# A change to a kernel

A Trainium2 kernel in raw Bass. Each change is traced through the code before it is run; then its result is given, and at the end why.

## The inputs

From the reference program:

~~~python
D_MODEL = 1024
BATCH = 1
SEQ = 128
DEPTH = 1
DEC_BATCH = 1
DEC_SEQ = 2048
PAST_LEN = 128
GRID_W = 64
D_HYENA = 512
D_RET = 512
N_RET_HEADS = 4
RET_HEAD_DIM = D_RET // N_RET_HEADS
RET_CHUNK = 128
SHORT_CONV = 3
FILTER_EMB = 33
FILTER_HIDDEN = 64
N_EXPERTS = 16
EC_CAPACITY_FACTOR = 2
D_EXPERT = 1024
ROPE_BASE = 10000.0
EPS = 1e-6
IN_COLS = 3 * D_HYENA + 4 * D_RET + 2 * D_MODEL
kernel_name = "hybrid_hyena_retention_ec_dit_step"
F32 = jnp.float32
~~~

The reference program's inputs, by name, type and shape:

~~~text
x_prompt: float32 [1, 128, 1024]
x_sample: float32 [1, 2048, 1024]
state_ret_fwd: float32 [1, 1, 4, 128, 128]
state_ret_bwd: float32 [1, 1, 4, 128, 128]
c: float32 [1, 1024]
c_ctx: float32 [1024]
w_mod: float32 [1, 1024, 6144]
b_mod: float32 [1, 6144]
norm1_g: float32 [1, 1024]
w_in: float32 [1, 1024, 5632]
hy_conv_w: float32 [1, 3, 1536]
hy_conv_b: float32 [1, 1536]
hy_f_w1: float32 [1, 33, 64]
hy_f_b1: float32 [1, 64]
hy_f_freq: float32 [1, 64]
hy_f_w2: float32 [1, 64, 64]
hy_f_b2: float32 [1, 64]
hy_f_w3: float32 [1, 64, 1024]
hy_decay: float32 [1, 1024]
hy_bias: float32 [1, 512]
ret_decay_fwd: float32 [1, 4]
ret_decay_bwd: float32 [1, 4]
ret_gn_g: float32 [1, 512]
w_hy_o: float32 [1, 512, 1024]
w_ret_o: float32 [1, 512, 1024]
w_out: float32 [1, 1024, 1024]
norm2_g: float32 [1, 1024]
w_router: float32 [1, 1024, 16]
w_e_gate: float32 [1, 16, 1024, 1024]
w_e_up: float32 [1, 16, 1024, 1024]
w_e_down: float32 [1, 16, 1024, 1024]
norm_f_g: float32 [1024]
~~~

## The kernel

This version passes the check below. Parts that the changes do not touch are left out, as marked.

~~~python
import numpy as np
import concourse.bass as bass
from concourse import mybir
from contextlib import ExitStack
F32 = mybir.dt.float32
I32 = mybir.dt.int32
BF16 = mybir.dt.bfloat16
F32R = mybir.dt.float32r
ALU = mybir.AluOpType
ACT = mybir.ActivationFunctionType
AX = mybir.AxisListType
P = 128
DM = 1024
KT = DM // P
LAT, CTX = 2048, 128
NLAT = LAT // P
NT = NLAT + 1
TOK = LAT + CTX
# ... lines 19 to 21 left out
NE, CAP, CCAP = 16, 2 * LAT // 16, 2 * CTX // 16
# ... lines 23 to 29 left out
        self.sem = sem
        self.steps, self.k, self.next = list(steps), len(steps), 0
# ... lines 32 to 34 left out
    def at(self, rnd, step):
        return (rnd + 2) * self.k + self.steps.index(step) + 1
    def inc(self, step):
        assert self.steps[self.next % self.k] == step, (self.steps[self.next % self.k], step)
        self.next += 1
        return self.sem, 1
# ... lines 41 to 50 left out
def product(pe, out, lhs, rhs, start, stop):
    pe.matmul(out, lhs[0], rhs[0], start=start, stop=False)
    pe.matmul(out, lhs[0], rhs[1], start=False, stop=False)
    return pe.matmul(out, lhs[1], rhs[0], start=False, stop=stop)
def makers(nc, ctx, s, phase):
    sb = lambda n, sh, dt=F32: ctx.enter_context(nc.sbuf_tensor(f"{phase}_{n}", sh, dt))
    pb = lambda n, sh: ctx.enter_context(nc.psum_tensor(f"{phase}_{n}", sh, F32))
    def sem(n):
        s["own"].append(s["stack"].enter_context(nc.semaphore(f"{phase}_{n}")))
        return s["own"][-1]
# ... lines 61 to 64 left out
        for sem in each if isinstance(each, list) else [each]:
            sp.sem_inc(sem, HAD)
def retire(sp, s):
    for sem in s["last"]:
        sp.sem_clear(sem)
def take(v, k):
    return bass.ds(v, k)
# ... lines 72 to 80 left out
    ahead, behind = (32 * j + n2).ravel().astype(f8), (LAT - 32 * j - n2).ravel().astype(f8)
# ... lines 82 to 96 left out
    up = np.zeros((P, 2, P))
# ... lines 98 to 120 left out
    cc = np.concatenate([np.cos(ph), np.sin(ph)], 1)
# ... lines 122 to 126 left out
    pos = np.arange(LAT)
# ... lines 128 to 149 left out
        sb, pb, sem, counted = makers(nc, ctx, s, "filters")
# ... lines 151 to 274 left out
                    pe.wait_ge(ast.sem, ast.at(t, "hid"))
# ... lines 276 to 290 left out
                    pe.wait_ge(ast.sem, ast.at(N2 + h, "hid"))
# ... lines 292 to 418 left out
def layout(x):
# ... lines 420 to 439 left out
    o["state_f"] = c(x["state_ret_fwd"][0, 0].transpose(1, 0, 2).reshape(P, 512))
    o["state_b"] = c(x["state_ret_bwd"][0, 0].transpose(1, 0, 2).reshape(P, 512))
    o["w_hy_o"] = c(x["w_hy_o"][0].reshape(CB, P, DM).transpose(1, 0, 2))
    o["w_ret_o"] = c(x["w_ret_o"][0].reshape(CB, P, DM).transpose(1, 0, 2))
    o["w_out"] = c(x["w_out"][0].reshape(KT, P, DM).transpose(1, 0, 2))
# ... lines 445 to 453 stand in the diff
    return {
        "own": [], "last": [], "stack": ExitStack(), "last_stack": ExitStack(),
        "ident": sb("ident", [P, P]),
# ... lines 457 to 484 left out
def phase_tokens(nc, d, s):
    with ExitStack() as ctx:
        sb, pb, sem, counted = makers(nc, ctx, s, "tokens")
        wh = sb("w_high", [P, 4, KT, 512], F32R)
        wl = sb("w_low", [P, 4, KT, 512], F32R)
# ... lines 490 to 495 left out
        hh = sb("h_high", [P, 2, KT, P], F32R)
        hl = sb("h_low", [P, 2, KT, P], F32R)
# ... lines 498 to 509 left out
        raw = sb("raw", [P, 8])
# ... lines 511 to 518 left out
        ldw, ldc = [sem(f"ld_w{n}") for n in range(3)], sem("ld_c")
# ... lines 520 to 524 left out
        rld = [sem(f"ld_rope{h}") for h in range(2)]
# ... lines 526 to 625 left out
                    pe.wait_ge(AF.sem, AF.at(t, "high"))
                    pe.wait_ge(VF.sem, VF.at(t, "low"))
# ... lines 628 to 673 left out
                    act.wait_ge(PF.sem, PF.at(t - 1, "xT"))
# ... lines 675 to 681 left out
                    act.wait_ge(PF.sem, PF.at(t, "xT"))
                    act.wait_ge(hst, 16 * t + HAD)
                    act.wait_ge(VF.sem, VF.at(t - 1, "low"))
# ... lines 685 to 730 left out
                    v.wait_ge(PF.sem, PF.at(t, "xT"))
                    v.wait_ge(hst, 16 * t + HAD)
                    v.wait_ge(AF.sem, AF.at(t - 1, "high"))
# ... lines 734 to 736 left out
                    v.wait_ge(AF.sem, AF.at(t, "high"))
# ... lines 738 to 761 left out
                    v.wait_ge(VB.sem, VB.at(t, name + "s2"))
# ... lines 763 to 824 left out
        sb, pb, sem, counted = makers(nc, ctx, s, "hyin")
        hh = sb("hT_high", [P, KT, TOK], F32R)
        hl = sb("hT_low", [P, KT, TOK], F32R)
        raw = sb("w_hy", [P, KT, P])
        wh = sb("w_high", [P, 2, KT, P], F32R)
        wl = sb("w_low", [P, 2, KT, P], F32R)
# ... lines 831 to 852 left out
        AW, VW = (counted(f"{n}_w_hy", [f"w{m}" for m in range(3)]) for n in ("act", "dve"))
        ldc = sem("ld_hyc")
# ... lines 855 to 947 left out
                def split(i, m):
                    slot = (3 * i + m) % 2
                    act.wait_ge(wld, i * 48 + 16 * (m + 1))
                    act.wait_ge(PS.sem, PS.at(i, "z04") if m == 2 else PS.at(i - 1, zs[m + 1][4]))
                    act.activation(wh[:, slot].rearrange("p a b -> p (a b)"), raw[:].rearrange("p a b -> p (a b)"),
                                   ACT.Copy).then_inc(*AW.inc(f"w{m}"))
# ... lines 954 to 992 left out
                def split(i, m):
                    slot = (3 * i + m) % 2
                    v.wait_ge(AW.sem, AW.at(i, f"w{m}"))
                    flat = lambda a: a.rearrange("p a b -> p (a b)")
                    v.tensor_tensor(flat(wl[:, slot]), flat(raw[:]), flat(wh[:, slot]).bitcast(F32), ALU.subtract)\
                     .then_inc(*VW.inc(f"w{m}"))
# ... lines 999 to 1044 left out
        sb, pb, sem, counted = makers(nc, ctx, s, "spectrum")
# ... lines 1046 to 1054 left out
        pu = pb("pu", [P, 4, 512])
# ... lines 1056 to 1078 left out
                def load(t, m):
                    sp.dma_start(ks[:, m], pairs("kspec")[take(t, 1)]).then_inc(ld[m], 16)
                    sp.dma_start(us[:, m], pairs("uspec")[take(t, 1)]).then_inc(ld[m], 16)
                    sp.dma_start(tg[:, m], d["tg"][take(t, 1)]).then_inc(ld[m], 16)
# ... lines 1083 to 1112 left out
                def back(t, m):
                    pe.wait_ge(VS.sem, VS.at(t, "p"))
                    pe.wait_ge(AB.sem, AB.at(t - 2, "q"))
                    pe.matmul(pq[:, m % 2, :], tg[:, m, 320:448], a[:, m % 2, :], start=True, stop=True)\
                      .then_inc(*PB.inc("q"))
# ... lines 1118 to 1127 left out
                def back(t, m, k=None):
                    act.wait_ge(PB.sem, PB.at(t, "q"))
                    act.activation(q[:, m % 2, :], pq[:, m % 2, :], ACT.Copy).then_inc(*AB.inc("q"))
# ... lines 1131 to 1160 left out
        sb, pb, sem, counted = makers(nc, ctx, s, "hyout")
# ... lines 1162 to 1170 left out
        pr = sb("pr", [P, 4, 512])
        yc = sb("yc", [P, CB, P])
        py = pb("py", [P, 4, 512])
        pc = pb("pc", [P, 3, 512])
        ldc, stc = sem("ld_c4"), sem("st_c4")
# ... lines 1176 to 1188 left out
                def load(i, h):
                    sp.dma_start(q[:, h], d["qspec"][:, :, take(i * P, P)]).then_inc(ld[h], 16)
                    sp.dma_start(x2[:, h, :], d["x2"][take(i, 1), :, 0:LAT]).then_inc(ld[h], 16)
# ... lines 1192 to 1256 left out
        sb, pb, sem, counted = makers(nc, ctx, s, "retention")
# ... lines 1258 to 1268 left out
        raw = sb("raw5", [P, 8])
# ... lines 1270 to 1283 left out
        ldc = sem("ld_c5")
# ... lines 1285 to 1319 left out
                        sp.wait_ge(GB.sem, GB.at(r - SL, "sum"))
# ... lines 1321 to 1356 left out
                        pe.wait_ge(GB.sem, GB.at(r - 1, "sum"))
# ... lines 1358 to 1365 left out
                def turn(r, h):
                    pe.wait_ge(VB.sem, VB.at(r, "y"))
                    pe.wait_ge(AY.sem, AY.at(r - 2, "yT"))
                    for e in range(HEADS):
                        cut = slice(P * e, P * e + P)
                        mm = pe.transpose(pY[:, h, cut], y[:, h, cut], s["ident"][:])
                    mm.then_inc(*PY.inc("yT"))
# ... lines 1373 to 1402 left out
                def body(r, m, k):
                    h = m % 2
                    act.wait_ge(VB.sem, VB.at(r, "mv3"))
                    act.activation(rstd[:, h, :], mv[:, h, :, 1], ACT.Sqrt, bias=eps[:]).then_inc(*AB.inc("std"))
# ... lines 1407 to 1437 left out
                v.tensor_tensor(mask[:], mask[:], s["ident"][:].unsqueeze(1).broadcast_to([P, HEADS, P]), ALU.add)\
# ... lines 1439 to 1490 left out
                    g.wait_ge(GB.sem, GB.at(r - 1, "sum"))
# ... lines 1492 to 1507 left out
def phase_merge(nc, d, s):
    HC = KT // 2
    ROUNDS = 2 * len(SPANS)
    with ExitStack() as ctx:
        sb, pb, sem, counted = makers(nc, ctx, s, "merge")
        raw = sb("w_gates", [P, KT, 2, P])
        wh = sb("w_gates_high", [P, HC, KT, 2, P], F32R)
        wl = sb("w_gates_low", [P, HC, KT, 2, P], F32R)
        wy = sb("w_y", [P, HC, 2, CB, P])
        hT = sb("hT6", [P, KT, 512])
        hh = sb("hT_high", [P, KT, 512], F32R)
        hl = sb("hT_low", [P, KT, 512], F32R)
        y = sb("y6", [P, 2, 2, CB, 512])
        yc = sb("y_context", [P, 2, CB, CTX])
        gate = sb("gate", [P, 2, 2, 512])
        part = sb("part", [P, 2, 512])
        m = sb("m6", [P, 2, 512])
        pg = pb("pg", [P, 2, 2, 512])
        py = pb("py6", [P, 2, 2, 512])
        gld = sem("ld_gates")
# ... lines 1528 to 1534 left out
        AH = counted("act_split", [f"h{q}" for q in range(KT)])
# ... lines 1536 to 1696 left out
def phase_out(nc, d, s):
    LOOP = NLAT - 2
    with ExitStack() as ctx:
        sb, pb, sem, counted = makers(nc, ctx, s, "out")
        wh = sb("w_out_high", [P, KT, DM], F32R)
        wl = sb("w_out_low", [P, KT, DM], F32R)
        w = sb("w_out", [P, KT, DM])
        wr = sb("w_router", [P, KT, NE])
        gate = sb("gate1", [P, 2, DM])
# ... lines 1706 to 1723 left out
        pr = pb("pr", [P, NE])
# ... lines 1725 to 1739 left out
        with nc.Block() as block:
            @block.sync
            def _(sp):
                had(sp, xst, rst)
                def load(t, h, at):
                    sp.wait_ge(VF.sem, VF.at(t - 2, "low"))
                    sp.dma_start(mT[:, h], d["merged"][:, :, take(at, P)]).then_inc(mld[h], 16)
# ... lines 1747 to 1750 left out
                def stores(t, h, k, more):
                    at, ahead = (t * P, (t + 2) * P) if isinstance(t, int) else (sp.snap(t * P), sp.snap((t + 2) * P))
# ... lines 1753 to 1788 left out
            def _(pe):
# ... lines 1790 to 1793 left out
                    pe.wait_ge(AF.sem, AF.at(t, "high"))
                    pe.wait_ge(VF.sem, VF.at(t, "low"))
# ... lines 1796 to 1804 left out
                def turn(t, h):
                    pe.wait_ge(VB.sem, VB.at(t, "h2"))
                    pe.wait_ge(AB.sem, AB.at(t - 1, "hT"))
                    pe.wait_ge(VB.sem, VB.at(t - 1, "hT"))
                    for q in range(KT):
                        mm = pe.transpose(tp[:, P * q:P * q + P], row[:, h, P * q:P * q + P], s["ident"][:])
                    mm.then_inc(*PB.inc("hT"))
# ... lines 1812 to 1834 left out
            def _(act):
# ... lines 1836 to 1844 left out
                def back(t, h, k, more):
# ... lines 1846 to 1875 left out
            def _(v):
# ... lines 1877 to 1879 left out
                    v.wait_ge(AF.sem, AF.at(t, "high"))
# ... lines 1881 to 1894 left out
                def back(t, h, k, n, more):
# ... lines 1896 to 1929 left out
                for t in range(LOOP + 1, NT + 1):
                    if t < NT:
                        back(t, t % 2, t // 2, int(t == NLAT), t + 2 < NT)
# ... lines 1933 to 1949 stand in the diff
        cand = sb("cand", [P, 2], I32)
        bit = sb("bit", [P, 2], I32)
        cnt = sb("cnt", [P, 2])
        met = sb("met", [P, 2], I32)
        need = sb("need", [P, 2])
        pos = sb("pos", [P, 3, P])
        ends = sb("ends", [P, 2])
        below = sb("below", [P, NLAT, CAP], BF16)
        below_c = sb("below_c", [P, CCAP], BF16)
        ones = sb("ones", [P, 1], BF16)
        ids = sb("ids", [P, 2, 3], I32)
# ... lines 1961 to 1984 stand in the diff
        CG, CP = counted("pool_gather", ["carry"]), counted("pool_add", ["before", "added"])
        spare = sb("spare9", [P, 4])
        R0 = counted("dve_arrange", ["zero", "a0", "a1", "ac", "prob", "thr", "bit"])
        RB = counted("dve_bits", ["cand", "cl", "cc", "met", "bit", "thr"])
        R1 = counted("dve_slots", ["gl", "gc", "need", "tl", "tc", "s0", "s1", "e0", "e1", "lim", "k0", "k1",
# ... lines 1990 to 2010 stand in the diff
                for h in range(2):
# ... lines 2012 to 2017 stand in the diff
                for dst, src in ((seg, d["seg"]), (caps[:], d["caps"]), (slot[:], d["slot"])):
# ... lines 2019 to 2062 stand in the diff
                    pe.wait_ge(RB.sem, RB.at(i, "cc"))
                    pe.matmul(pi[:, 0:2], seg[:, 0:P], cnt[:], start=True, stop=True).then_inc(*QB.inc("sum"))
                for name, ready, half, src in (("above", "gc", 0, cnt), ("ahead", "e1", 1, ends), ("slots", "f1", 1, ends)):
                    pe.wait_ge(R1.sem, R1.at(0, ready))
                    pe.matmul(pi[:, 0:2], seg[:, P * half:P * half + P], src[:], start=True, stop=True)\
# ... lines 2068 to 2074 stand in the diff
                    pe.wait_ge(VM.sem, VM.at(e, "mc"))
                    pe.wait_ge(VI.sem, VI.at(e - 1, "i2"))
                    for half in range(2):
                        for n in range(NLAT):
# ... lines 2079 to 2143 stand in the diff
                AG.give(act)
# ... lines 2145 to 2181 stand in the diff
                for b in range(2):
# ... lines 2183 to 2189 stand in the diff
                v.wait_ge(ldc, 80)
                parts = lambda a, n: a[:, 0:2, :] if n == 0 else a[:, 2, :]
                with v.Fori(0, BITS, 1) as i:
                    v.wait_ge(RB.sem, RB.at(i - 1, "thr"))
                    v.tensor_tensor(cand[:], thr[:], bit[:], ALU.bitwise_or).then_inc(*RB.inc("cand"))
                    v.wait_ge(RB.sem, RB.at(i, "cand"))
                    for n, name in enumerate(("cl", "cc")):
                        v.tensor_scalar(parts(over, n), parts(prob, n), cand[:, n:n + 1].bitcast(F32), 0.0, ALU.is_ge,
                                        ALU.add, accum_out=cnt[:, n:n + 1]).then_inc(*RB.inc(name))
                    v.wait_ge(QB.sem, QB.at(i, "sum"))
# ... lines 2200 to 2223 left out
                v.wait_ge(Q1.sem, Q1.at(0, "ahead"))
# ... lines 2225 to 2230 left out
                v.tensor_tensor(tie[:], tie[:], over[:], ALU.add).then_inc(*R1.inc("sel"))
                done("sel")
                running(tie, "p", "f")
                v.wait_ge(Q1.sem, Q1.at(0, "slots"))
                v.tensor_copy(need[:], pi[:, 0:2]).then_inc(*R1.inc("off"))
                done("off")
                for n in range(2):
# ... lines 2238 to 2244 stand in the diff
                    g, b = n // 2, n % 2
                    v.tensor_scalar(below[:, n, :], slot[:], pos[:, b, take(e * 8 + g, 1)], None, ALU.is_ge)\
                     .then_inc(*VM.inc(f"m{n}"))
                def passed_context(e):
                    v.tensor_scalar(below_c[:], slot[:, 0:CCAP], pos[:, 2, take(e * 8, 1)], None, ALU.is_ge)\
                     .then_inc(*VM.inc("mc"))
                def numbers(e, h, k):
                    v.wait_ge(PI.sem, PI.at(e, "ids"))
                    if not (isinstance(k, int) and k == 0):
                        v.wait_ge(ga, e * 48 - 48)
# ... lines 2255 to 2315 stand in the diff
                g.memset(spare[:], 0.0).then_inc(pc, 1)
                g.wait_ge(pc, 1)
                CG.give(g)
                CP.give(g)
                def carry(steps, name, column):
                    g.tensor_tensor(spare[:, column:column + 1], spare[:, 0:1], spare[:, 0:1], ALU.add)\
                     .then_inc(*steps.inc(name))
# ... lines 2323 to 2329 stand in the diff
                        g.indirect_dma_start(xs[0:m, n, :], None, d["h2"],
                                             bass.IndirectOffsetOnAxis(ap=ids[0:m, h, n:n + 1], axis=0)).then_inc(ga, 16)
                gather(0, 0)
# ... lines 2333 to 2339 stand in the diff
                        g.indirect_dma_start(d["xacc"], bass.IndirectOffsetOnAxis(ap=sids[0:m, h, n:n + 1], axis=0),
                                             ye[0:m, n, :], None, compute_op=ALU.add).then_inc(sc[h], 16)
                    g.wait_ge(sc[h], 48 * (k + 1))
                    carry(CP, "added", 3)
                experts(g, body)
                for h in range(2):
                    g.wait_ge(sc[h], 48 * NE // 2)
def phase_final(nc, d, s):
    SL = 4
    with ExitStack() as ctx:
        sb, pb, sem, counted = makers(nc, ctx, s, "final")
# ... lines 2351 to 2356 left out
        ldc, cv = sem("ld_cf"), sem("consts_f")
# ... lines 2358 to 2366 left out
        with nc.Block() as block:
            @block.sync
            def _(sp):
                had(sp, st)
                def load(t, m):
                    sp.dma_start(x[:, m], d["xacc"][take(t * P, P), :]).then_inc(ld[m], 16)
# ... lines 2373 to 2393 left out
            def _(act):
                AS.give(act)
                act.wait_ge(cv, 1)
                def body(t, m, k):
                    act.wait_ge(ld[m], 16 * (k + 1))
                    act.wait_ge(VS.sem, VS.at(t - SL // 2, "y") if False else VS.at(t - 2, "y"))
                    act.activation(junk[:], x[:, m], ACT.Square, scale=DM ** -0.5, accum_out=rstd[:, m:m + 1])\
                       .then_inc(*AS.inc("sq"))
                    act.wait_ge(AS.sem, AS.at(t, "sq"))
                    act.activation(rstd[:, m:m + 1], rstd[:, m:m + 1], ACT.Sqrt, bias=eps[:]).then_inc(*AS.inc("std"))
                in_loop(act, body)
            @block.vector
            def _(v):
# ... lines 2407 to 2409 left out
                def body(t, m, k):
                    v.wait_ge(AS.sem, AS.at(t, "std"))
                    v.reciprocal(rstd[:, m:m + 1], rstd[:, m:m + 1]).then_inc(*VS.inc("rstd"))
                    v.wait_ge(st[m], 16 * k + HAD)
                    v.wait_ge(VS.sem, VS.at(t, "rstd"))
                    v.scalar_tensor_tensor(y[:, m], x[:, m], rstd[:, m:m + 1], gf[:], ALU.mult, ALU.mult)\
                     .then_inc(*VS.inc("y"))
# ... lines 2417 to 2450 left out
~~~

## The check

Each version is built for the chip and then run in the instruction-level simulator with its race detector on. The run must end, and the outputs must be finite and agree with the reference within bounds. A version can fail by a data race, a semaphore race, a deadlock, NaN or inf, wrong values, a read of memory that it has not written, or a refusal by the build. The simulator fills memory that was never written with NaN and refuses most reads of bytes that still belong to an earlier tile. The race detector takes semaphore waits and drains, with what follows from them, as order. Queue order serves between TensorE's matmuls and transposes, except in the row-tile case below; on another engine it does not order a compute instruction's write after an earlier compute instruction's read, whatever the distance. It also counts as data races, when nothing orders them, two engines on one PSUM bank and 32-partition quadrant, reads included; two matmuls from different row tiles of one tiling mode into one bank and quadrant; and two Pool instructions in which different Q7 cores both read or both write the same 16 partitions, the cores being counted from each operand's start partition. A wait on an engine's compute instruction covers its earlier compute instructions. Most reads of SBUF or PSUM bytes last written under another tensor's name are refused, padding included.

## Change 1, to the kernel above

~~~diff
--- before.py
+++ after.py
@@ -445,9 +445,10 @@
     o["norm2_g"] = c(x["norm2_g"])
     o["norm_f_g"] = c(x["norm_f_g"].reshape(1, DM))
     o["w_router"] = c(x["w_router"][0].reshape(KT, P, NE).transpose(1, 0, 2))
-    o["w_gate"] = c(x["w_e_gate"][0].reshape(NE, KT, P, 4, 256).transpose(0, 3, 2, 1, 4))
-    o["w_up"] = c(x["w_e_up"][0].reshape(NE, KT, P, 4, 256).transpose(0, 3, 2, 1, 4))
-    o["w_down"] = c(x["w_e_down"][0].reshape(NE, 4, 2, P, DM).transpose(0, 1, 3, 2, 4))
+    gate, up = (x[n][0].reshape(NE, KT, P, KT, P).transpose(0, 3, 2, 1, 4).reshape(NE, KT, P, DM)
+                for n in ("w_e_gate", "w_e_up"))
+    rows = {"g": gate, "u": up, "d": x["w_e_down"][0].reshape(NE, KT, P, DM)}
+    o["w_stream"] = c(np.stack([rows[n[0]][:, int(n[1])] for n in STREAM], 1).reshape(NE * NS, P, DM))
     return o
 def persistent(nc, ctx):
     sb = lambda n, sh, dt=F32: ctx.enter_context(nc.sbuf_tensor(n, sh, dt))
@@ -1933,17 +1934,17 @@
                     router(t - 1, (t - 1) % 2)
 SLOTS = CAP + CCAP
 GROUPS = [(0, P), (P, P), (CAP, CCAP)]
-CTX_LO = CAP + 2 * CCAP
-HID = CTX_LO + CCAP + CAP
+STREAM = ["g0", "u0"] + sum([[f"g{f}", f"u{f}", f"d{f - 1}"] for f in range(1, KT)], []) + [f"d{KT - 1}"]
+NS = len(STREAM)
+RING, STAGE = 12, 4
+CTX_HI, CTX_LO, CTX_W = 64, 64 + 2 * CCAP, 64 + P
 def phase_experts(nc, d, s):
     BITS = 30
     with ExitStack() as ctx:
         sb, pb, sem, counted = makers(nc, ctx, s, "experts")
-        wg = sb("wg", [P, 4, KT, 256])
-        wu = sb("wu", [P, 4, KT, 256])
-        wdh = sb("w_down_high", [P, 4, 2, DM], F32R)
-        wdl = sb("w_down_low", [P, 4, 2, DM], F32R)
-        raw = sb("w_down_row", [P, DM])
+        raw = sb("w_raw", [P, STAGE, DM])
+        wh = sb("w_high", [P, RING, DM], F32R)
+        wl = sb("w_low", [P, RING, DM], F32R)
         caps = sb("caps", [P, 2])
         slot = sb("slot", [P, CAP])
         thr = sb("thr", [P, 2], I32)
@@ -1961,24 +1962,24 @@
         sids = sb("sids", [P, 2, 3], I32)
         vals = sb("vals", [P, 2, 3])
         xs = sb("xg", [P, 3, ROW])
-        xT = sb("xT9", [P, KT, SLOTS])
+        xh = sb("xT_high", [P, 2, KT, SLOTS], F32R)
+        xl = sb("xT_low", [P, 2, KT, SLOTS], F32R)
         act_g = sb("act_g", [P, SLOTS])
         full = sb("full", [P, SLOTS])
-        hid = sb("hid", [P, KT, HID], F32R)
-        clow = sb("clow", [CCAP, 512])
+        hh = sb("hid_high", [P, 2, CAP], F32R)
+        hl = sb("hid_low", [P, 2, CAP], F32R)
+        hc = sb("hid_context", [P, 2, CTX_W + 64], F32R)
+        cc = sb("context_rows", [CCAP, 3, 512])
         ye = sb("ye", [P, 3, DM])
         arr, prob, over, tie, scan = (ye[:].rearrange("p a b -> p (a b)")[:, 3 * P * n:3 * P * n + 3 * P]
                                       .rearrange("p (a b) -> p a b", b=P) for n in range(5))
         seg = ye[:].rearrange("p a b -> p (a b)")[:, 15 * P:17 * P]
         gate2 = sb("gate2", [P, 2, DM])
-        pg = pb("pg9", [P, 2, 512])
-        pu = pb("pu9", [P, 2, 512])
-        px = pb("px9", [P, 2, 512])
-        pi = pb("pi9", [P, 512])
+        bank = pb("bank9", [P, 8, 512])
+        pg, pu, pd, pcx, px = bank[:, 0, :], bank[:, 1, :], bank[:, 2:6, :], bank[:, 6, :], bank[:, 7, :]
+        pr, pi = bank[:, 2:4, :], bank[:, 7, SLOTS:SLOTS + 4]
         ldc = sem("ld_c9")
-        gld = [sem(f"ld_g{j}") for j in range(4)]
-        uld = [sem(f"ld_u{j}") for j in range(4)]
-        rld = sem("ld_d")
+        rld = [sem(f"ld_raw{j}") for j in range(STAGE)]
         ga = sem("gather")
         sc = [sem(f"added{h}") for h in range(2)]
         pc = sem("pool_spare")
@@ -1990,21 +1991,21 @@
                                           "sel", "p0", "p1", "f0", "f1", "off", "q0", "q1", "pos", "ones"])
         QB = counted("pe_bits", ["sum"])
         Q1 = counted("pe_route", ["prob", "above", "ahead", "slots", "pos"])
-        PG = counted("pe_gu", [f"{n}{f}" for f in range(KT) for n in "gu"])
+        PW = counted("pe_stream", STREAM)
         PI = counted("pe_ids", ["ids"])
         PX = counted("pe_xT", [f"x{k}" for k in range(KT)])
-        PD = counted("pe_dn", [f"d{n}" for n in range(6)])
+        PD = counted("pe_dn", [f"d{n}" for n in range(4)])
+        AW, VW = counted("act_high", STREAM), counted("dve_low", STREAM)
         AG = counted("act_g", [f"g{f}" for f in range(KT)])
-        AX = counted("act_xT", [f"x{k}" for k in range(KT)])
-        VG = counted("dve_hid", [f"{n}{f}" for f in range(KT) for n in "mlh"])
-        AH = counted("act_hid", [f"h{f}" for f in range(KT)])
-        AW, VW = counted("act_wd", [f"w{f}" for f in range(KT)]), counted("dve_wd", [f"w{f}" for f in range(KT)])
-        AC, VC = counted("act_ctx", ["c0", "c1"]), counted("dve_ctx", ["sum0", "sum1"])
+        AX, VX = (counted(f"{n}_xT", [f"x{k}" for k in range(KT)]) for n in ("act", "dve"))
+        VG = counted("dve_hid", [f"{n}{f}" for f in range(KT) for n in "mlc"])
+        AH = counted("act_hid", [f"{n}{f}" for f in range(KT) for n in "hc"])
+        AC, VC = counted("act_ctx", ["c0", "c1", "c2"]), counted("dve_ctx", ["sum0", "sum1"])
         empty = sem("empty")
         VM = counted("dve_below", [f"m{n}" for n in range(NLAT)] + ["mc"])
         VI = counted("dve_ids", ["i0", "i2"])
-        VX = counted("dve_keep", ["s0", "s2", "v0", "v2"])
-        VD = counted("dve_dn", [f"d{n}" for n in range(6)])
+        VK = counted("dve_keep", ["s0", "s2", "v0", "v2"])
+        VD = counted("dve_dn", [f"d{n}" for n in range(4)] + ["c"])
         LOOP = NE - 2
         def experts(eng, body):
             with eng.Fori(0, LOOP // 2, 1) as i:
@@ -2012,6 +2013,10 @@
                     body(i * 2 + h, h, i, True, True)
             for e in range(LOOP, NE):
                 body(e, e % 2, e // 2, e + 1 < NE, e + 2 < NE)
+        def ahead(e, at):
+            return (e, at) if at < NS else (e + 1, at - NS)
+        def back(e, at):
+            return (e, STREAM[at]) if at >= 0 else (e - 1, STREAM[at + NS])
         with nc.Block() as block:
             @block.sync
             def _(sp):
@@ -2019,44 +2024,26 @@
                     sp.dma_start(dst, src).then_inc(ldc, 16)
                 for n in range(2):
                     sp.dma_start(gate2[:, n, :], d["mod"][n:n + 1, 5 * DM:6 * DM].partition_broadcast(P)).then_inc(ldc, 16)
-                def load_gate(e, j):
-                    sp.dma_start(wg[:, j], d["w_gate"][take(e, 1), j]).then_inc(gld[j], 16)
-                def load_up(e, j):
-                    sp.dma_start(wu[:, j], d["w_up"][take(e, 1), j]).then_inc(uld[j], 16)
-                follow = {2: (load_gate, 0), 3: (load_up, 0), 4: (load_gate, 1), 5: (load_up, 1)}
-                def loads(e, more):
-                    for f in range(KT):
-                        sp.wait_ge(VW.sem, VW.at(e, f"w{f - 1}") if f else VW.at(e - 1, f"w{KT - 1}"))
-                        sp.dma_start(raw[:].unsqueeze(1), d["w_down"][take(e, 1), f // 2, :, f % 2, :].rearrange("e p c -> p e c"))\
-                          .then_inc(rld, 16)
-                        if more and f in follow:
-                            load, j = follow[f]
-                            sp.wait_ge(PG.sem, PG.at(e, f"u{2 * j + 1}"))
-                            load(e + 1, j)
-                    if more:
-                        for j in range(4):
-                            for load in (load_gate, load_up):
-                                if (load, j) not in follow.values():
-                                    sp.wait_ge(PG.sem, PG.at(e, f"u{2 * j + 1}"))
-                                    load(e + 1, j)
-                sp.wait_ge(ldc, 80)
-                for j in range(4):
-                    load_gate(0, j)
-                    load_up(0, j)
-                with sp.Fori(0, NE - 1, 1) as e:
-                    loads(e, True)
-                loads(NE - 1, False)
-                sp.wait_ge(VW.sem, VW.at(NE - 1, f"w{KT - 1}"))
+                def loads(e):
+                    for at in range(NS):
+                        r, name = back(e, at - STAGE)
+                        sp.wait_ge(VW.sem, VW.at(r, name))
+                        sp.dma_start(raw[:, at % STAGE:at % STAGE + 1, :],
+                                     d["w_stream"][take(e * NS + at, 1)].rearrange("e p c -> p e c"))\
+                          .then_inc(rld[at % STAGE], 16)
+                with sp.Fori(0, NE, 1) as e:
+                    loads(e)
+                sp.wait_ge(VW.sem, VW.at(NE - 1, STREAM[-1]))
                 retire(sp, s)
             @block.tensor
             def _(pe):
-                for steps in (PG, PI, PX, PD):
+                for steps in (PW, PI, PX, PD):
                     steps.give(pe)
                 for steps in (QB, Q1):
                     steps.give(pe)
                 pe.wait_ge(R0.sem, R0.at(0, "ac"))
                 for n in range(3):
-                    mm = pe.transpose(px[:, 0, P * n:P * n + P], arr[:, n, :], s["ident"][:])
+                    mm = pe.transpose(pr[:, 0, P * n:P * n + P], arr[:, n, :], s["ident"][:])
                 mm.then_inc(*Q1.inc("prob"))
                 pe.wait_ge(ldc, 80)
                 with pe.Fori(0, BITS, 1) as i:
@@ -2068,7 +2055,7 @@
                       .then_inc(*Q1.inc(name))
                 pe.wait_ge(R1.sem, R1.at(0, "q1"))
                 for n in range(3):
-                    mm = pe.transpose(px[:, 1, P * n:P * n + P], scan[:, n, :], s["ident"][:])
+                    mm = pe.transpose(pr[:, 1, P * n:P * n + P], scan[:, n, :], s["ident"][:])
                 mm.then_inc(*Q1.inc("pos"))
                 pe.wait_ge(R1.sem, R1.at(0, "ones"))
                 def index(e):
@@ -2079,65 +2066,70 @@
                             pe.matmul(pi[:, half:half + 1], below[:, n, P * half:P * half + P], ones[:],
                                       start=(n == 0), stop=(n == NLAT - 1))
                     pe.matmul(pi[0:CCAP, 2:3], below_c[:], ones[:], start=True, stop=True).then_inc(*PI.inc("ids"))
-                def turn(e):
-                    pe.wait_ge(ga, e * 48 + 48)
+                def turn(q, to):
+                    for n, (at, m) in enumerate(GROUPS):
+                        mm = pe.transpose(to[:, at:at + m], xs[0:m, n, P * q:P * q + P], s["ident"][0:m, 0:m])
+                    mm.then_inc(*PX.inc(f"x{q}"))
+                def turn_next(e, q):
+                    if q == 0:
+                        pe.wait_ge(ga, e * 48 + 48)
+                    pe.wait_ge(VX.sem, VX.at(e, f"x{q - 1}") if q else VX.at(e - 1, f"x{KT - 1}"))
+                    turn(q, px)
+                def column(e, h, f, name, to):
+                    at = STREAM.index(f"{name}{f}")
+                    pe.wait_ge(VW.sem, VW.at(e, f"{name}{f}"))
+                    w = at % RING
                     for q in range(KT):
-                        pe.wait_ge(AX.sem, AX.at(e, f"x{q - 2}") if q >= 2 else AX.at(e - 1, f"x{q + KT - 2}"))
-                        if q < 2:
-                            pe.wait_ge(VD.sem, VD.at(e - 2, f"d{4 + q}"))
-                        for n, (at, m) in enumerate(GROUPS):
-                            mm = pe.transpose(px[:, q % 2, at:at + m], xs[0:m, n, P * q:P * q + P],
-                                              s["ident"][0:m, 0:m])
-                        mm.then_inc(*PX.inc(f"x{q}"))
-                def gate_up(e, h, k):
-                    for f in range(KT):
-                        j, c = f // 2, f % 2
-                        if c == 0:
-                            pe.wait_ge(gld[j], (k * 2 + h) * 16 + 16)
-                            pe.wait_ge(uld[j], (k * 2 + h) * 16 + 16)
-                        if f == 0:
-                            pe.wait_ge(AX.sem, AX.at(e, f"x{KT - 1}"))
-                        for w, p, name, steps in ((wg, pg, "g", AG), (wu, pu, "u", VG)):
-                            free = {"g": "g", "u": "m"}[name]
-                            pe.wait_ge(steps.sem, steps.at(e, f"{free}{f - 2}") if f >= 2 else
-                                       steps.at(e - 1, f"{free}{f + KT - 2}"))
-                            for q in range(KT):
-                                mm = pe.matmul(p[:, f % 2, 0:SLOTS], w[:, j, q, P * c:P * c + P], xT[:, q, :],
-                                               start=(q == 0), stop=(q == KT - 1))
-                            mm.then_inc(*PG.inc(f"{name}{f}"))
-                def down(e, h, k, more):
-                    pe.wait_ge(VW.sem, VW.at(e, f"w{KT - 1}"))
-                    pe.wait_ge(VG.sem, VG.at(e, f"h{KT - 1}"))
-                    for n in range(6):
-                        (at, m), c = GROUPS[n // 2], n % 2
-                        if n < 2 and more:
-                            pe.wait_ge(AX.sem, AX.at(e + 1, f"x{KT - 2 + n}"))
-                        if n >= 2:
-                            pe.wait_ge(VD.sem, VD.at(e, f"d{n - 2}"))
-                        elif not more:
-                            pe.wait_ge(VD.sem, VD.at(e - 1, f"d{4 + n}"))
-                        for f in range(KT):
-                            high, low = (x[:, f // 2, f % 2, 512 * c:512 * c + 512] for x in (wdh, wdl))
-                            first, last = f == 0, f == KT - 1
-                            if n < 4:
-                                rows = hid[:, f, at:at + m], hid[:, f, CTX_LO + CCAP + at:CTX_LO + CCAP + at + m]
-                                mm = product(pe, px[0:m, n % 2, :], rows, (high, low), first, last)
-                            else:
-                                rows = hid[:, f, CAP:CTX_LO + CCAP]
-                                pe.matmul(px[0:3 * CCAP, n % 2, :], rows, high, start=first, stop=False)
-                                mm = pe.matmul(px[0:3 * CCAP, n % 2, :], rows, low, start=False, stop=last)
-                        mm.then_inc(*PD.inc(f"d{n}"))
+                        cut = slice(P * q, P * q + P)
+                        mm = product(pe, to[:, 0:SLOTS], (wh[:, w, cut], wl[:, w, cut]), (xh[:, h, q, :], xl[:, h, q, :]),
+                                     q == 0, q == KT - 1)
+                    mm.then_inc(*PW.inc(f"{name}{f}"))
+                def down(e, f):
+                    w, j = STREAM.index(f"d{f}") % RING, f % 2
+                    first, last = f == 0, f == KT - 1
+                    pe.wait_ge(VW.sem, VW.at(e, f"d{f}"))
+                    pe.wait_ge(VG.sem, VG.at(e, f"c{f}"))
+                    for n in range(4):
+                        if first:
+                            pe.wait_ge(VD.sem, VD.at(e - 1, f"d{n}"))
+                        rows, cut = slice(P * (n // 2), P * (n // 2) + P), slice(512 * (n % 2), 512 * (n % 2) + 512)
+                        mm = product(pe, pd[:, n, :], (hh[:, j, rows], hl[:, j, rows]), (wh[:, w, cut], wl[:, w, cut]),
+                                     first, last)
+                        if last:
+                            mm.then_inc(*PD.inc(f"d{n}"))
+                    if first:
+                        pe.wait_ge(VC.sem, VC.at(e - 1, "sum0"))
+                        pe.wait_ge(AC.sem, AC.at(e - 1, "c2"))
+                    for c, at in enumerate((CTX_HI, 0)):
+                        cut = slice(512 * c, 512 * c + 512)
+                        pe.matmul(pcx, hc[:, j, at:at + P], wh[:, w, cut], start=first and c == 0, stop=False)
+                        mm = pe.matmul(pcx, hc[:, j, at:at + P], wl[:, w, cut], start=False, stop=last and c == 1)
+                    mm.then_inc(*PW.inc(f"d{f}"))
                 index(0)
-                turn(0)
+                pe.wait_ge(ga, 48)
+                for q in range(KT):
+                    turn(q, bank[:, q, :])
+                pe.wait_ge(VX.sem, VX.at(0, f"x{KT - 1}"))
                 index(1)
                 pe.wait_ge(empty, 1)
                 def body(e, h, k, one, two):
-                    gate_up(e, h, k)
+                    for f in range(KT):
+                        if f == 0:
+                            pe.wait_ge(VX.sem, VX.at(e, f"x{KT - 1}"))
+                        pe.wait_ge(AG.sem, AG.at(e, f"g{f - 1}") if f else AG.at(e - 1, f"g{KT - 1}"))
+                        column(e, h, f, "g", pg)
+                        if one and f >= KT // 2:
+                            turn_next(e + 1, 2 * f - KT)
+                        pe.wait_ge(VG.sem, VG.at(e, f"m{f - 1}") if f else VG.at(e - 1, f"m{KT - 1}"))
+                        column(e, h, f, "u", pu)
+                        if one and f >= KT // 2:
+                            turn_next(e + 1, 2 * f - KT + 1)
+                        if f:
+                            down(e, f - 1)
                     if two:
+                        pe.wait_ge(VX.sem, VX.at(e + 1, f"x{KT - 1}"))
                         index(e + 2)
-                    if one:
-                        turn(e + 1)
-                    down(e, h, k, one)
+                    down(e, KT - 1)
                 experts(pe, body)
             @block.scalar
             def _(act):
@@ -2145,37 +2137,57 @@
                 AX.give(act)
                 for steps in (AH, AW, AC):
                     steps.give(act)
-                def turned(e):
-                    act.wait_ge(PG.sem, PG.at(e - 1, f"u{KT - 1}"))
-                    for q in range(KT):
-                        act.wait_ge(PX.sem, PX.at(e, f"x{q}"))
-                        act.activation(xT[:, q, :], px[:, q % 2, 0:SLOTS], ACT.Copy).then_inc(*AX.inc(f"x{q}"))
-                turned(0)
+                def split(e, at, k6):
+                    name, r = STREAM[at], at % STAGE
+                    act.wait_ge(rld[r], k6 * 16 + 16 * (at // STAGE + 1))
+                    pe_round, freed = back(e, at - RING)
+                    act.wait_ge(PW.sem, PW.at(pe_round, freed))
+                    act.activation(wh[:, at % RING, :], raw[:, r, :], ACT.Copy).then_inc(*AW.inc(name))
+                def splits(e, f, more):
+                    for at in range(3 * f + 8, 3 * f + 11):
+                        if at < NS or more:
+                            r, to = ahead(e, at)
+                            yield r, to
+                def turned(e, h, q, src):
+                    act.wait_ge(PX.sem, PX.at(e, f"x{q}"))
+                    act.activation(xh[:, h, q, :], src[:, 0:SLOTS], ACT.Copy).then_inc(*AX.inc(f"x{q}"))
+                for at in range(8):
+                    split(0, at, 0)
+                for q in range(KT):
+                    turned(0, 0, q, bank[:, q, :])
                 def body(e, h, k, one, two):
                     for f in range(KT):
-                        act.wait_ge(PG.sem, PG.at(e, f"g{f}"))
+                        todo = list(splits(e, f, one))
+                        for r, to in todo[0:2]:
+                            split(r, to, r * 6)
+                        act.wait_ge(PW.sem, PW.at(e, f"g{f}"))
                         act.wait_ge(VG.sem, VG.at(e, f"m{f - 1}") if f else VG.at(e - 1, f"m{KT - 1}"))
-                        act.activation(act_g[:], pg[:, f % 2, 0:SLOTS], ACT.Silu).then_inc(*AG.inc(f"g{f}"))
+                        act.activation(act_g[:], pg[:, 0:SLOTS], ACT.Silu).then_inc(*AG.inc(f"g{f}"))
+                        if one and f >= KT // 2:
+                            if f == KT // 2:
+                                act.wait_ge(PW.sem, PW.at(e - 1, f"u{KT - 1}"))
+                            turned(e + 1, 1 - h, 2 * f - KT, px)
+                        for r, to in todo[2:3]:
+                            split(r, to, r * 6)
                         act.wait_ge(VG.sem, VG.at(e, f"m{f}"))
-                        if f == 0:
-                            act.wait_ge(PD.sem, PD.at(e - 1, "d5"))
-                        act.activation(hid[:, f, 0:SLOTS], full[:], ACT.Copy).then_inc(*AH.inc(f"h{f}"))
-                        act.wait_ge(rld, e * (16 * KT) + 16 * (f + 1))
-                        act.activation(wdh[:, f // 2, f % 2, :], raw[:], ACT.Copy).then_inc(*AW.inc(f"w{f}"))
-                    if one:
-                        turned(e + 1)
-                    for c in range(2):
-                        act.wait_ge(PD.sem, PD.at(e, f"d{4 + c}"))
-                        act.wait_ge(VD.sem, VD.at(e, "d4") if c else VD.at(e - 1, "d5"))
-                        act.activation(clow[:], px[2 * CCAP:3 * CCAP, c, :], ACT.Copy).then_inc(*AC.inc(f"c{c}"))
+                        act.wait_ge(PW.sem, PW.at(e, f"d{f - 2}") if f >= 2 else PW.at(e - 1, f"d{f + KT - 2}"))
+                        act.activation(hh[:, f % 2, :], full[:, 0:CAP], ACT.Copy).then_inc(*AH.inc(f"h{f}"))
+                        act.activation(hc[:, f % 2, CTX_HI:CTX_HI + CCAP], full[:, CAP:SLOTS], ACT.Copy)\
+                           .then_inc(*AH.inc(f"c{f}"))
+                        if one and f >= KT // 2:
+                            turned(e + 1, 1 - h, 2 * f - KT + 1, px)
+                    act.wait_ge(PW.sem, PW.at(e, f"d{KT - 1}"))
+                    act.wait_ge(VD.sem, VD.at(e - 1, "c"))
+                    for c, at in enumerate((2 * CCAP, 4 * CCAP, 6 * CCAP)):
+                        act.activation(cc[:, c, :], pcx[at:at + CCAP, :], ACT.Copy).then_inc(*AC.inc(f"c{c}"))
                 experts(act, body)
             @block.vector
             def _(v):
-                for steps in (VG, VM, VI, VX, VD, VW, VC):
+                for steps in (VG, VM, VI, VX, VK, VD, VW, VC):
                     steps.give(v)
                 for steps in (R0, RB, R1):
                     steps.give(v)
-                v.memset(hid[:, :, SLOTS:CTX_LO].bitcast(F32), 0.0).then_inc(empty, 1)
+                v.memset(hc[:].bitcast(F32), 0.0).then_inc(empty, 1)
                 v.memset(arr[:], 0.0).then_inc(*R0.inc("zero"))
                 v.wait_ge(R0.sem, R0.at(0, "zero"))
                 lat = s["aff"][:, 0:NLAT, :].rearrange("p (g b) e -> p b e g", b=2)
@@ -2183,7 +2195,7 @@
                     v.tensor_copy(arr[:, b, :].rearrange("p (e g) -> p e g", g=8), lat[:, b]).then_inc(*R0.inc(f"a{b}"))
                 v.tensor_copy(arr[:, 2, 0:P:8], s["aff"][:, NLAT, :]).then_inc(*R0.inc("ac"))
                 v.wait_ge(Q1.sem, Q1.at(0, "prob"))
-                v.tensor_copy(prob[:].rearrange("p a b -> p (a b)"), px[:, 0, 0:3 * P]).then_inc(*R0.inc("prob"))
+                v.tensor_copy(prob[:].rearrange("p a b -> p (a b)"), pr[:, 0, 0:3 * P]).then_inc(*R0.inc("prob"))
                 v.memset(thr[:], 0).then_inc(*R0.inc("thr"))
                 v.memset(bit[:], 1 << (BITS - 1)).then_inc(*R0.inc("bit"))
                 v.wait_ge(R0.sem, R0.at(0, "bit"))
@@ -2238,7 +2250,7 @@
                     v.tensor_scalar(flat(scan, n), flat(scan, n), need[:, n:n + 1], None, ALU.add)\
                      .then_inc(*R1.inc(f"q{n}"))
                 v.wait_ge(Q1.sem, Q1.at(0, "pos"))
-                v.tensor_copy(pos[:].rearrange("p a b -> p (a b)"), px[:, 1, 0:3 * P]).then_inc(*R1.inc("pos"))
+                v.tensor_copy(pos[:].rearrange("p a b -> p (a b)"), pr[:, 1, 0:3 * P]).then_inc(*R1.inc("pos"))
                 v.memset(ones[:], 1.0).then_inc(*R1.inc("ones"))
                 done("ones")
                 def passed(e, n):
@@ -2255,61 +2267,93 @@
                     v.tensor_copy(ids[:, h, 0:2], pi[:, 0:2]).then_inc(*VI.inc("i0"))
                     v.tensor_scalar(ids[0:CCAP, h, 2:3], pi[0:CCAP, 2:3], float(LAT), None, ALU.add)\
                      .then_inc(*VI.inc("i2"))
-                for e in range(2):
-                    v.wait_ge(PI.sem, PI.at(e - 1, "ids"))
-                    for n in range(NLAT):
-                        passed(e, n)
-                    passed_context(e)
-                    numbers(e, e, 0)
-                def body(e, h, k, one, two):
+                def split(e, at):
+                    name = STREAM[at]
+                    v.wait_ge(AW.sem, AW.at(e, name))
+                    v.tensor_tensor(wl[:, at % RING, :], raw[:, at % STAGE, :], wh[:, at % RING, :].bitcast(F32),
+                                    ALU.subtract).then_inc(*VW.inc(name))
+                def turned(e, h, q, src):
+                    v.wait_ge(AX.sem, AX.at(e, f"x{q}"))
+                    v.tensor_tensor(xl[:, h, q, :], src[:, 0:SLOTS], xh[:, h, q, :].bitcast(F32), ALU.subtract)\
+                     .then_inc(*VX.inc(f"x{q}"))
+                def keep(e, h):
                     v.wait_ge(ga, e * 48 + 48)
                     v.wait_ge(CP.sem, CP.at(e - 2, "added"))
                     v.wait_ge(VI.sem, VI.at(e, "i2"))
-                    v.tensor_copy(sids[:, h, 0:2], ids[:, h, 0:2]).then_inc(*VX.inc("s0"))
-                    v.tensor_copy(sids[0:CCAP, h, 2:3], ids[0:CCAP, h, 2:3]).then_inc(*VX.inc("s2"))
+                    v.tensor_copy(sids[:, h, 0:2], ids[:, h, 0:2]).then_inc(*VK.inc("s0"))
+                    v.tensor_copy(sids[0:CCAP, h, 2:3], ids[0:CCAP, h, 2:3]).then_inc(*VK.inc("s2"))
                     v.tensor_copy(vals[:, h, 0:2], xs[:, 0:2, take(e + DM, 1)].rearrange("p a b -> p (a b)"))\
-                     .then_inc(*VX.inc("v0"))
-                    v.tensor_copy(vals[0:CCAP, h, 2:3], xs[0:CCAP, 2, take(e + DM, 1)]).then_inc(*VX.inc("v2"))
+                     .then_inc(*VK.inc("v0"))
+                    v.tensor_copy(vals[0:CCAP, h, 2:3], xs[0:CCAP, 2, take(e + DM, 1)]).then_inc(*VK.inc("v2"))
+                for n in range(NLAT):
+                    passed(0, n)
+                passed_context(0)
+                numbers(0, 0, 0)
+                v.wait_ge(PI.sem, PI.at(0, "ids"))
+                for n in range(NLAT):
+                    passed(1, n)
+                passed_context(1)
+                for at in range(8):
+                    split(0, at)
+                for q in range(KT):
+                    turned(0, 0, q, bank[:, q, :])
+                keep(0, 0)
+                numbers(1, 1, 0)
+                def body(e, h, k, one, two):
                     for f in range(KT):
-                        v.wait_ge(AG.sem, AG.at(e, f"g{f}"))
-                        v.wait_ge(PG.sem, PG.at(e, f"u{f}"))
-                        if f == 0:
-                            v.wait_ge(PD.sem, PD.at(e - 1, "d5"))
-                        v.wait_ge(VG.sem, VG.at(e, f"h{f - 1}") if f else VG.at(e - 1, f"h{KT - 1}"))
-                        v.tensor_tensor(full[:], pu[:, f % 2, 0:SLOTS], act_g[:], ALU.mult)\
-                         .then_inc(*VG.inc(f"m{f}"))
-                        v.wait_ge(VG.sem, VG.at(e, f"m{f}"))
-                        v.wait_ge(AH.sem, AH.at(e, f"h{f}"))
-                        for name, (at, n), to in (("l", (0, CAP), CTX_LO + CCAP), ("h", (CAP, CCAP), CTX_LO)):
-                            v.tensor_tensor(hid[:, f, to:to + n], full[:, at:at + n],
-                                            hid[:, f, at:at + n].bitcast(F32), ALU.subtract).then_inc(*VG.inc(f"{name}{f}"))
-                        v.wait_ge(AW.sem, AW.at(e, f"w{f}"))
-                        v.tensor_tensor(wdl[:, f // 2, f % 2, :], raw[:], wdh[:, f // 2, f % 2, :].bitcast(F32),
-                                        ALU.subtract).then_inc(*VW.inc(f"w{f}"))
-                        if two:
+                        todo = [ahead(e, at) for at in range(3 * f + 8, 3 * f + 11) if at < NS or one]
+                        if f:
+                            for r, to in todo[0:2]:
+                                split(r, to)
+                        if two and f < 6:
                             if f == 0:
                                 v.wait_ge(PI.sem, PI.at(e + 1, "ids"))
                             for n in range(3 * f, min(3 * f + 3, NLAT)):
                                 passed(e + 2, n)
-                            if f == KT - 2:
+                            if f == 5:
                                 passed_context(e + 2)
+                        if one and f == KT // 2:
+                            keep(e + 1, 1 - h)
+                        if one and f >= KT // 2:
+                            turned(e + 1, 1 - h, 2 * f - KT, px)
+                        v.wait_ge(AG.sem, AG.at(e, f"g{f}"))
+                        v.wait_ge(PW.sem, PW.at(e, f"u{f}"))
+                        v.wait_ge(VG.sem, VG.at(e, f"c{f - 1}") if f else VG.at(e - 1, f"c{KT - 1}"))
+                        v.wait_ge(AH.sem, AH.at(e, f"c{f - 1}") if f else AH.at(e - 1, f"c{KT - 1}"))
+                        v.tensor_tensor(full[:], pu[:, 0:SLOTS], act_g[:], ALU.mult).then_inc(*VG.inc(f"m{f}"))
+                        for r, to in todo[2:3] if f else todo[0:1]:
+                            split(r, to)
+                        v.wait_ge(VG.sem, VG.at(e, f"m{f}"))
+                        v.wait_ge(AH.sem, AH.at(e, f"c{f}"))
+                        v.tensor_tensor(hl[:, f % 2, :], full[:, 0:CAP], hh[:, f % 2, :].bitcast(F32), ALU.subtract)\
+                         .then_inc(*VG.inc(f"l{f}"))
+                        v.tensor_tensor(hc[:, f % 2, CTX_LO:CTX_LO + CCAP], full[:, CAP:SLOTS],
+                                        hc[:, f % 2, CTX_HI:CTX_HI + CCAP].bitcast(F32), ALU.subtract)\
+                         .then_inc(*VG.inc(f"c{f}"))
+                        if not f:
+                            for r, to in todo[1:3]:
+                                split(r, to)
+                        if one and f >= KT // 2:
+                            turned(e + 1, 1 - h, 2 * f - KT + 1, px)
                     if two:
                         numbers(e + 2, h, k + 1)
                     v.wait_ge(CP.sem, CP.at(e - 1, "added"))
-                    v.wait_ge(VX.sem, VX.at(e, "v2"))
-                    for n in range(6):
+                    for n in range(4):
                         g, c = n // 2, n % 2
-                        m = GROUPS[g][1]
                         v.wait_ge(PD.sem, PD.at(e, f"d{n}"))
-                        rows = px[0:m, c, :]
-                        if g == 2:
-                            v.wait_ge(AC.sem, AC.at(e, f"c{c}"))
-                            v.tensor_tensor(clow[:], px[0:m, c, :], clow[:], ALU.add).then_inc(*VC.inc(f"sum{c}"))
-                            v.wait_ge(VC.sem, VC.at(e, f"sum{c}"))
-                            rows = clow[:]
-                        v.scalar_tensor_tensor(ye[0:m, g, 512 * c:512 * c + 512], rows, vals[0:m, h, g:g + 1],
-                                               gate2[0:m, g // 2, 512 * c:512 * c + 512], ALU.mult, ALU.mult)\
+                        if n == 0:
+                            v.wait_ge(VK.sem, VK.at(e, "v2"))
+                        v.scalar_tensor_tensor(ye[:, g, 512 * c:512 * c + 512], pd[:, n, :], vals[:, h, g:g + 1],
+                                               gate2[:, 0, 512 * c:512 * c + 512], ALU.mult, ALU.mult)\
                          .then_inc(*VD.inc(f"d{n}"))
+                    v.wait_ge(AC.sem, AC.at(e, "c0"))
+                    v.tensor_tensor(cc[:, 0, :], pcx[0:CCAP, :], cc[:, 0, :], ALU.add).then_inc(*VC.inc("sum0"))
+                    v.wait_ge(AC.sem, AC.at(e, "c2"))
+                    v.tensor_tensor(cc[:, 1, :], cc[:, 1, :], cc[:, 2, :], ALU.add).then_inc(*VC.inc("sum1"))
+                    v.wait_ge(VC.sem, VC.at(e, "sum1"))
+                    v.scalar_tensor_tensor(ye[0:CCAP, 2, :], cc[:, 0:2, :].rearrange("p a b -> p (a b)"),
+                                           vals[0:CCAP, h, 2:3], gate2[0:CCAP, 1, :], ALU.mult, ALU.mult)\
+                     .then_inc(*VD.inc("c"))
                 experts(v, body)
             @block.gpsimd
             def _(g):
@@ -2323,7 +2367,7 @@
                 def gather(e, h):
                     g.wait_ge(VI.sem, VI.at(e, "i2"))
                     g.wait_ge(PX.sem, PX.at(e - 1, f"x{KT - 1}"))
-                    g.wait_ge(VX.sem, VX.at(e - 1, "v2"))
+                    g.wait_ge(VK.sem, VK.at(e - 1, "v2"))
                     g.wait_ge(CG.sem, CG.at(e - 1, "carry"))
                     carry(CG, "carry", 1)
                     for n, (at, m) in enumerate(GROUPS):
@@ -2333,7 +2377,7 @@
                 def body(e, h, k, one, two):
                     if one:
                         gather(e + 1, 1 - h)
-                    g.wait_ge(VD.sem, VD.at(e, "d5"))
+                    g.wait_ge(VD.sem, VD.at(e, "c"))
                     g.wait_ge(CP.sem, CP.at(e - 1, "added"))
                     carry(CP, "before", 2)
                     for n, (at, m) in enumerate(GROUPS):
~~~

### Trace

1. The hunks in order.
- Layout: `w_stream`, [NE*NS, P, DM], replaces three weight tensors.
- Constants: `STREAM`, `NS`, `RING` 12, `STAGE` 4, `CTX_HI` 64, `CTX_LO` 96, `CTX_W` 192.
- Buffers: `raw`, `wh`, `wl`, double `xh`/`xl`, `hh`/`hl`, `hc`, `cc`; one PSUM tensor `bank` of 8 banks.
- Semaphores: `rld` x4, `PW`, new `VX`, `VK`; `AH`, `VG`, `AC`, `VD` reshaped.
- SP: one stream of loads; its `ldc` wait goes.
- PE: `column`, `down`, interleaved `turn_next`, `index` moved.
- ACT and DVE: splits, turned halves, context rows, `keep`.
- Pool: waits renamed to `VK` and `VD` "c".

2. Layout. `STREAM` has 2+21+1 = 24 entries: g0 0, u0 1, g_f 3f-1, u_f 3f, d_{f-1} 3f+1, d7 23. The gate becomes [e,f,p,q,c], and `column` reads `P * q` cuts with p as contraction. Down rows are f blocks. The indices agree. 24 divides by 12 and by 4, so ring and stage slots repeat per expert.

3. Space, bytes per partition. Old: 135168 weights + 8704 + 17920 + 2048 = 163840. New: 16384+49152+49152 + 34816 + 4096 + 2048 + 6144 = 161792, so it shrinks. PSUM uses 8 banks, as `phase_merge` does.

4. Loads. `load at` waits `VW` of at-4; DVE's split reads `raw` after ACT's, so both reads are covered. ACT waits `k6 * 16 + 16 * (at // STAGE + 1)`: six loads per slot per expert, so for e=1, at=8: 96+48 = 144, the ninth load on slot 0. Only one load per slot semaphore is in flight. The dropped SP `ldc` wait protected none of these buffers; PE and DVE still wait `ldc` 80.

5. Increment order. AW/VW: prologue 0..7, then body f gives 3f+8..3f+10: f=0 8,9,10; f=5 23 and next 0,1; f=7 next 5,6,7. For e=15 only 8..23 remain, 16 entries. PE increments g0,u0,g1,u1,d0,...,g7,u7,d6,d7, which matches `STREAM`. PX runs 0,1 at f=4 to 6,7 at f=7. VM: 3f to 15, then "mc" at f=5. All builder assertions hold.

6. Can the ring deadlock? ACT at f first waits for stream items 3f-4 and 3f-3: f=1 needs d7 of e-1 and g0; f=2 needs g1 and u1; f=7 needs g6 and u6. The third is d_{f-2} (u0 at f=1). PE reaches d_{f-2} after u_{f-1}, needing m_{f-2} and c_{f-2}, all produced in earlier steps. PE's g_f was split about three steps before. At e's f=0 the waits are g7,u7,d6 of e-1. No cycle here.

7. Is there a cycle through the turns? At f=4 PE does g4, then x0, which waits `ga` for gather e+1. Pool issues that after scatter e-1, which needs VD(e-1,"c"), `VI` and `VK` from body e-1 or the prologue. DVE takes turned(x0) before waiting `AG`; ACT does silu first, then turned(x0). PE's x1 waits VX x0, after u4. ACT takes x1 after h4/c4, DVE after c4. DVE's third split follows m_f, while ACT's precedes its wait on m_f. The order is consistent. `index(e+2)` waits x7, "mc" and VI(e+1), all ahead of DVE's `numbers`.

8. Prologue. DVE does numbers(0), masks for 1, splits, turned, keep(0), numbers(1). PE turns all of expert 0 into banks 0..7 after `ga` 48, which follows VI i2 and so DVE's `pos` and `pi` reads. `index(1)` waits VX x7. Pool's gather(0) needs only VI(0). It resolves; bank 7 has no overlapping access.

9. Bank 7 in the loop holds `px` columns 0..271 and `pi` 272..275. ACT reads q, DVE reads q after AX, PE writes q+1 after VX. After `index(e+2)`, the next bank 7 write is x0 of e+2, which waits gather(e+2), itself after VI(e+2,"i2"). The flag clearing by the count matmuls hurts nothing, since transposes do not accumulate and the groups in `pi` run one after another.

10. Banks 0 and 1: g_f waits AG g_{f-1}, u_f waits m_{f-1}. Banks 2..5: first down waits VD d_n of e-1, and each keeps one group open alone in its bank. Bank 6 waits sum0 and c2 of e-1.

11. Bank 6 contents. Window 64:192 puts high on rows 0..15 and low on rows 32..47; window 0:128 puts high on rows 64..79 and low on 96..111. Everything else in `hc` is zero from `memset(hc[:]...)`, over all 2x256 columns; PE waits `empty`. So adding the other half's window adds zero, and one start=True for M=128 covers every quadrant. `cc[0]` is row 32 plus row 0; `cc[1]+cc[2]` is the second 512 columns. The result is complete.
Could ACT's c1/c2 collide with DVE's `pcx[0:CCAP, :]`? DVE waits c0, while c1 and c2 read quadrants 2 and 3; DVE reads quadrant 0. The Trainium skill's PSUM page makes the collision unit bank x quadrant, so there is none.

12. SBUF reuse. `hh[j]`/`hc[j]` wait PW d_{f-2}, or d6/d7 of e-1; DVE's low parts wait AH c_f. `full` waits both VG and AH c_{f-1}. `act_g` waits m_{f-1}. `xh[1-h]` waits PW(e-1,u7), and `xl` follows by AX. `wl` follows AW, which followed PW. `cc` waits VD(e-1,"c").

13. Same-engine DVE hazards. `numbers(e+2)` overwrites `ids[h]` that keep(e) read. Keep(e) ran at f=4 of body e-1; the later `v.wait_ge(VG.sem, VG.at(e, f"m{f}"))` of that body waits on a later DVE instruction and covers it. keep(e+1) overwriting `vals[1-h]` read in body e-1 is covered by the same wait at f=0..3. `sids[1-h]` waits CP(e-1,"added"). For e=0 keep(0) is followed by m-waits before numbers(2). In `cc`, sum1 is waited before the final read. The context store reaches Pool by VD "c".

14. Gather(e+1) overwrites `xs` after PX(e,x7) and VK(e,"v2"), the last readers. `keep(e+1)` and `turn_next` wait the full `ga` count. In the last bodies, e=14 still turns 15, and e=15 has no turns or indexes.

15. Legality and numbers: ACT reads PSUM at partitions 32, 64, 96 into partition 0; DVE has one PSUM tensor input each time; moving widths are 272 and 512; F32R operands are written as F32R, or as zeros. High/low products drop only low x low, so gate and up remain close to fp32. The body of `give` is left out, but every new set (PW, VX, VK, AW, VW, AH, AC, VC) is given.

16. No fault stands. The riskiest new access is bank 7 shared by `px` and `pi`, closed by `pe.wait_ge(VX.sem, VX.at(e + 1, f"x{KT - 1}"))` and the `ga` wait in `turn_next`; next is the split read of bank 6, closed by quadrants. The forecast is a pass.

Verdict before the run: it passes the check (chance of passing: 85 in 100).

### Result

The version passed the check. It also gave the right result on a Trainium2 chip.

## Why change 1 passed

A near version failed with a data race:

~~~text
PsumBankConflict: PSUM bank conflict (core 0): Activation READ(experts_bank9) and the earlier PE WRITE(experts_bank9) both use PSUM bank 7, partitions 0-31, and nothing orders them: the earlier instruction is PE instruction #7890 and engine Activation is only synchronized with PE instructions through #7858.
Prior Instruction I-10907 :  PE Matmult out=[dt.float32@experts_bank9_set+3857:[[4096, 128], [1, 1]]] in=[dt.bfloat16@experts_ones_set:[[1, 128], [1, 1]], dt.bfloat16@experts_below_set+3968:[[4096, 128], [1, 128]]] start_tensor_calc=False stop_tensor_calc=True tile_size=(128, 128) tile_position=(0, 0) 
[cut]
~~~

From that version to this one:

~~~diff
--- before.py
+++ after.py
@@ -2110,4 +2110,5 @@
                 for q in range(KT):
                     turn(q, bank[:, q, :])
+                pe.wait_ge(VX.sem, VX.at(0, f"x{KT - 1}"))
                 index(1)
                 pe.wait_ge(empty, 1)
@@ -2127,4 +2128,5 @@
                             down(e, f - 1)
                     if two:
+                        pe.wait_ge(VX.sem, VX.at(e + 1, f"x{KT - 1}"))
                         index(e + 2)
                     down(e, KT - 1)
~~~

The riskiest place is bank 7. `px` is `bank[:, 7, :]`, and `pi` is `bank[:, 7, SLOTS:SLOTS + 4]`. The old kernel gave them separate PSUM tensors. The check counts two engines on one bank and 32-partition quadrant as a race, whatever the columns.

The new `pe.wait_ge(VX.sem, ...)` before `index` keeps it right. DVE's x7 subtract increments `VX` after waiting for `AX` x7, so one wait covers both engines' reads of bank 7.

The near version lacked both waits. Its message names a PE matmul at offset 3857 = 7 × 512 + 272 + 1, the second `pi` column. The `below` offset 3968 = 15 × 256 + 128 makes it the last matmul of that half. ACT was ordered only through #7858, and #7890 is 32 later, exactly the 2 × 16 latent matmuls of `index`. So #7858 is likely the last x7 transpose and the reader ACT's x7 copy.

No `down` fits in that gap, so the pair is likely prologue `turn` and `index(1)`. By the code, the loop had the same hole: the `VM` and `VI` waits in `index(e + 2)` do not cover the x7 reads, and neither do the waits of `down(e, 6)`. That site was not run on its own.

The trace in hindsight. The forecast was right. Steps 8 and 16 decided it: they cite the `VX` x7 waits, and step 16 names bank 7, shared by `px` and `pi`, as the riskiest access. Step 7 lists the loop's wait too. Step 9 covers transposes and the later reuse of the bank but leaves the x7-to-`index` handover to those steps. The recounts hold: 161792 bytes against 163840, `rld` value 144, and rows 0, 32, 64 and 96 for the context parts. The pass settles the simulator's view of the ring and the turn order. The separate chip run gave the right result. Step 15 leaves the body of `give` open as a left-out part.

To carry over. When two PSUM tensors on separate banks are folded into one bank, check that each TensorE write to one part waits for every engine still reading the other part in the same 32-partition quadrant, even at disjoint columns.
